# A change to a kernel

A Trainium2 kernel in raw Bass. Each change is traced through the code before it is run; then its result is given, and at the end why.

## The inputs

From the reference program:

~~~python
D_MODEL = 1024
BATCH = 1
SEQ = 256
DEPTH = 2
CHUNK = 64
N_A = DEPTH // 2
N_B = DEPTH - N_A
N_DENSE = (DEPTH + 1) // 2
N_MOE = DEPTH // 2
GMLP_CHUNK = 128
A_FFN = 6 * D_MODEL
A_HALF = A_FFN // 2
A_GROUPS = 8
A_GROUP_DIM = A_HALF // A_GROUPS
B_HEAD_DIM = 64
B_HEADS = D_MODEL // B_HEAD_DIM
Q_BLOCK = 128
D_FF = ((8 * D_MODEL // 3 + 255) // 256) * 256
N_EXPERTS = 8
TOP_K = 2
D_EXPERT = 7 * D_MODEL // 2
RMS_EPS = 1e-6
NEG_INF = -1e30
HEAD_DIM = 64
ROT_DIM = HEAD_DIM // 4
ROPE_THETA = 500000.0
DIL_GROUPS = ((128, 1), (512, 4), (2048, 16))
HEADS_PER_DIL_GROUP = 2
N_HEADS_A = len(DIL_GROUPS) * HEADS_PER_DIL_GROUP
N_HEADS_B = 6
N_HEADS_M = 4
MOBA_BLOCK = 256
MOBA_TOPK = 3
MOBA_Q_CHUNK = 32
N_MEM = 256
D_FF_2 = 4 * D_MODEL
N_BRANCH = 3
WIDTH_A = N_HEADS_A * HEAD_DIM
WIDTH_A_OUT = HEADS_PER_DIL_GROUP * HEAD_DIM
WIDTH_B = N_HEADS_B * HEAD_DIM
WIDTH_M = N_HEADS_M * HEAD_DIM
D_IN = 3 * WIDTH_A + 3 * WIDTH_B + WIDTH_M + N_BRANCH * D_MODEL
def setup_inputs(seed=0):
    out = dict(first_inputs(seed))
    for name, value in second_inputs(seed + 1).items():
        if name != "x":
            out[name + "_2"] = value
    return out
def setup_inputs(seed=0):
    import zlib
    import numpy as np
    out = dict(_drawn_inputs(seed))
    spreads = {}
    factors = {'a_v_norm_g': 3.173,
     'kv_norm_g': 8.0,
     'kv_b_f': 3.658,
     'k_norm_g': 3.925,
     'b_norm_g': 4.478,
     'q_norm_g': 8.0,
     'norm_mix_2': 3.945,
     'norm_mem_2': 8.0}
    for name, (base, spread) in spreads.items():
        noise = np.random.default_rng([zlib.crc32(name.encode()), seed]).standard_normal(out[name].shape)
        drawn = base * np.exp(spread * noise) if base else spread * noise
        out[name] = jnp.asarray(drawn.astype(out[name].dtype))
    for name, factor in factors.items():
        out[name] = (out[name] * factor).astype(out[name].dtype)
    return out
~~~

## The kernel

This version passes the check below. Parts that the changes do not touch are left out, as marked.

~~~python
import itertools
from contextlib import ExitStack
import concourse.bass as bass
from concourse import mybir
F32 = mybir.dt.float32
F32R = mybir.dt.float32r
BF16 = mybir.dt.bfloat16
I32 = mybir.dt.int32
U32 = mybir.dt.uint32
ALU = mybir.AluOpType
ACT = mybir.ActivationFunctionType
AX = mybir.AxisListType
P = 128
S = 256
NT = S // P
D = 1024
# ... lines 17 to 27 left out
HEADS = D // HD
N_EXP = 8
D_EXP = 3584
NS = D_EXP // BANK
SLOTS = P
# ... lines 33 to 41 left out
UNIT = 2048
# ... lines 43 to 57 left out
    two = lambda *k: [(*k, 0), (*k, 1)]
# ... lines 59 to 103 left out
    last = [None, None]
# ... lines 105 to 123 left out
NORMS = {k: n for n, k in enumerate(["A", "V", "F", "KV", "K", "Q", "M", "X", "Mem", "U"])}
LATE = {k: n for n, k in enumerate(["A", "F", "KV", "M", "X", "Mem", "U"])}
XRS = {k: n for n, k in enumerate(["O0", "Y0", "Y"])}
H_STAGE = {k: n for n, k in enumerate(["A", "F", "B", "X", "U"])}
# ... lines 128 to 133 left out
            keys += [("dn", g - 1, i) for i in range(2)]
    return keys + [("dn", N_STEP - 1, i) for i in range(2)]
EXPERT = expert_units()
# ... lines 137 to 143 stand in the diff
    out = []
    for t in range(NT):
        n = 8 // (t + 1)
# ... lines 147 to 185 left out
BESIDE1 = [[0, 1], [2], [3], [4], [6], [5], [7]]
AHEAD1 = [("bi", 2, 0), ("bi", 2, 1), ("bi", 2, 1), ("bi", 2, 1), ("bi", 3, 0), None, None]
# ... lines 188 to 194 stand in the diff
            return ctx.enter_context(nc.sbuf_tensor(name, shape, dt))
        def sem(name):
            return ctx.enter_context(nc.semaphore(name))
        def two_views(name, shape):
            offset = (nc.sbuf_base + 31) // 32 * 32
            rounded = sb(name + "_r", shape, F32R)
            return nc.alloc_sbuf_tensor_at(name, shape, F32, offset=offset), rounded
        raw = sb("raw", [P, RING, UNIT])
        w_hi = sb("w_hi", [P, RING, UNIT], F32R)
        w_lo = sb("w_lo", [P, RING, UNIT], F32R)
        h = sb("h", [P, NT, D])
        xr, xr_hi = two_views("xr", [P, NT, D])
        x_hi = sb("x_hi", [P, KC, S], F32R)
        x_lo = sb("x_lo", [P, KC, S], F32R)
        t_hi = sb("t_hi", [P, KC, S], F32R)
        t_lo = sb("t_lo", [P, KC, S], F32R)
        gu = sb("gu", [P, NT, BANK])
        pr = sb("pr", [P, NT, BANK])
        arena = sb("arena", [P, 6 * NT * D])
        qz, qzr = two_views("qz", [P, HEADS, S])
        kT, kTr = two_views("kT", [P, KC, S])
        cst = sb("cst", [P, N_CST])
        sml = sb("sml", [P, N_SML])
        identb = sb("identb", [P, P], BF16)
        maskb = sb("maskb", [P, N_MASK, P], BF16)
        wf2 = sb("wf2", [P, KC, 2 * HEADS], F32R)
        wr2 = wf2[:, :, 0:2 * N_EXP]
        ss = sb("ss", [P, NT])
        var = sb("var", [P, 2 * HEADS])
        sd = sb("sd", [P, 2 * HEADS])
        rs = sb("rs", [P, 2 * HEADS])
        rsn = sb("rsn", [P, len(LATE), NT])
        ssv = sb("ssv", [P, NT, NA])
        nmx = sb("nmx", [P, 2, 8])
        sums = sb("sums", [P, NT, HEADS])
# ... lines 230 to 235 stand in the diff
        iota8 = cst[:, C_IOTA:C_IOTA + N_EXP]
        ones = cst[:, C_ONES:C_ONES + P]
        ones2 = cst[:, C_ONES:C_ONES + S]
        mask_f = gu[:, :, :].rearrange("p t n -> p (t n)")[:, 0:N_MASK * P]
        def slab(n, width=NT * D, at=0):
            return arena[:, n * NT * D + at:n * NT * D + at + width]
        v_a = slab(0, NT * A_HALF).rearrange("p (t n) -> p t n", t=NT)
        gv_b = slab(3, A_HALF)
        wsT = slab(4, A_GROUPS * P, at=D).rearrange("p (g i) -> p g i", g=A_GROUPS)
        ws = slab(5, A_GROUPS * P).rearrange("p (g j) -> p g j", g=A_GROUPS)
        wsr = slab(5).rearrange("p (t g i) -> p t g i", t=NT, g=A_GROUPS)
        k_t = slab(0).rearrange("p (t n) -> p t n", t=NT)
        v_t = slab(1).rearrange("p (t n) -> p t n", t=NT)
        q_t = slab(2).rearrange("p (t n) -> p t n", t=NT)
        gate_t = slab(3).rearrange("p (t n) -> p t n", t=NT)
        sq_t = slab(4).rearrange("p (t n) -> p t n", t=NT)
        k_more = slab(5).rearrange("p (h n) -> p h n", h=KC)
        fz, fa, fe, ncum = [qz[:, i, :] for i in range(4)]
        wf = kT[:, 0, 0:KC * HEADS].rearrange("p (k n) -> p k n", k=KC)
        wr = kT[:, 1, 0:KC * N_EXP].rearrange("p (k n) -> p k n", k=KC)
        gq = slab(3, 1)
# ... lines 257 to 264 left out
        hg = slab(0).rearrange("p (t d) -> p t d", t=NT)
        gm_b = slab(1, D)
        lg = slab(1, NT * 8, at=D).rearrange("p (t n) -> p t n", t=NT)
        mx8 = slab(1, NT * 8, at=D + 16).rearrange("p (t n) -> p t n", t=NT)
        mi8 = slab(1, NT * 8, at=D + 32).bitcast(U32).rearrange("p (t n) -> p t n", t=NT)
        mif = slab(1, NT * 8, at=D + 48).rearrange("p (t n) -> p t n", t=NT)
        gw = slab(1, NT * 4, at=D + 64).rearrange("p (t n) -> p t n", t=NT)
        one1 = slab(1, NT * 8, at=D + 80).rearrange("p (t n) -> p t n", t=NT)
        chosen = slab(1, NT * 8, at=D + 96).rearrange("p (t n) -> p t n", t=NT)
        gate1 = slab(1, NT * 8, at=D + 112).rearrange("p (t n) -> p t n", t=NT)
        gate2 = slab(1, NT * 8, at=D + 128).rearrange("p (t n) -> p t n", t=NT)
        gates = slab(1, NT * 16, at=D + 144).rearrange("p (t n) -> p t n", t=NT)
        place = slab(1, NT * 16, at=D + 176).rearrange("p (t n) -> p t n", t=NT)
        most = slab(1, 2, at=D + 208)
        both_places = slab(1, NT * 8, at=D + 224).rearrange("p (t n) -> p t n", t=NT)
        first_place = slab(1, NT * 8, at=D + 240).rearrange("p (t n) -> p t n", t=NT)
        two_places = slab(1, NT * 2, at=D + 256).rearrange("p (t n) -> p t n", t=NT)
        in_last = slab(1, NT * 2, at=D + 260).rearrange("p (t n) -> p t n", t=NT)
# ... lines 283 to 289 stand in the diff
        gat = slab(3, NT * 3 * D).rearrange("p (t n) -> p t n", t=NT)
        rot = pr[:, :, :].rearrange("p t n -> p (t n)")[:, 0:768].rearrange("p (f g h r) -> p f g h r", f=4, g=2, h=12)
        gfin = slab(0, D)
        Y = ctx.enter_context(nc.psum_tensor("Y", [P, 4, BANK], F32))
# ... lines 294 to 304 left out
        def gathered(e):
            slot = e % 3
            if slot == 2:
                return t_hi[:, :, SLOTS:2 * SLOTS], t_lo[:, :, SLOTS:2 * SLOTS]
            tok = slice(slot * SLOTS, (slot + 1) * SLOTS)
# ... lines 310 to 312 left out
                return T[:, 3 - f, :]
            return Y[:, 3 - f % 2, :]
# ... lines 315 to 321 stand in the diff
            return 8 * m + 2 * f + half + 1
        def expert_tokens_no(e):
# ... lines 324 to 348 left out
        xr_split = sem("xr_split")
        s_mem = sem("s_mem")
        s_gfin = sem("s_gfin")
        s_zero = sem("s_zero")
# ... lines 353 to 371 left out
        h_done = sem("h_done")
# ... lines 373 to 430 left out
        e_disp = sem("e_disp")
        e_gath = sem("e_gath")
# ... lines 433 to 441 left out
        e_yhi = sem("e_yhi")
        y_zero = sem("y_zero")
# ... lines 444 to 449 stand in the diff
        y_added = sem("y_added")
        e_half = sem("e_half")
# ... lines 452 to 487 left out
        def h_no(stage, t, l=None):
            n = H_STAGE[stage] * NT + t + 1
            return n if l is None else l * (2 * NT) + n
# ... lines 491 to 511 left out
        def late(key, t):
            return rsn[:, LATE[key], t:t + 1]
# ... lines 514 to 548 left out
        def _(sp):
# ... lines 550 to 561 left out
            sp.sem_inc(e_lo, E_RAW)
            npass = sp.alloc_register("npass")
            with sp.Fori(0, npass) as ps:
                base = sp.snap(ps * N_EU)
# ... lines 566 to 573 left out
            units = sp.snap(passes * N_EU + (E_RAW - RING + 1))
            for l in range(DEPTH):
                for u in range(N_FIRST, N_FIRST + N_LAYER):
                    if l == 0 and u < N_FIRST + RING:
                        sp.wait_ge(e_lo, units + (u - N_FIRST))
                    if u == N_FIRST + RING:
                        sp.wait_ge(h_done, h_no("X", 1, l))
                        sp.dma_start(memr, mem.rearrange("b (t p) d -> p (b t) d", p=P)).then_inc(s_mem, 16)
                    sp.wait_ge(lo_ready, l * N_LAYER + (u + 1 - RING))
                    sp.dma_start(raw[:, unit_slot(u), :], w_layer[l, u - N_FIRST]).then_inc(loaded[unit_slot(u)], 16)
# ... lines 584 to 591 left out
        def _(pool):
# ... lines 593 to 597 left out
                pool.dma_start(gv_b[:, cols], gv_d[cols].partition_broadcast(P)).then_inc(s_gv[c], 16)
            pool.dma_start(mask_f, masks_d).then_inc(s_mask, 16)
            pool.dma_start(cst[:, P:N_CST], cst_d[:, P:N_CST]).then_inc(s_rest, 16)
# ... lines 601 to 606 stand in the diff
            pool.wait_ge(pv_done, item_no(N_I1 - 1))
            pool.dma_start(gm_b, gm_d.partition_broadcast(P)).then_inc(s_gm, 16)
            pool.wait_ge(s_gm, 16)
            for t in range(NT):
                pool.wait_ge(h_done, h_no("B", t))
                pool.tensor_tensor(hg[:, t, :], h[:, t, :], gm_b, ALU.mult).then_inc(hg_ready, 1)
            pool.wait_ge(hg_ready, NT)
            pool.memset(gm_b[0:1, :], 0.0).then_inc(y_zero, 1)
# ... lines 615 to 629 stand in the diff
            pool.memset(qz[:, :, :], 0.0).then_inc(s_zero, 1)
            for l in range(DEPTH):
                if l == DEPTH - 1:
                    pool.wait_ge(pv_done, item_no(N_I2 - 1, l))
                    pool.dma_start(gfin, gfin_d.partition_broadcast(P)).then_inc(s_gfin, 16)
                for t in range(NT):
                    pool.wait_ge(branch, pj_no(2, t, l))
                    pool.tensor_tensor(xr[:, t, :], gat[:, t, 0:D], gat[:, t, 2 * D:3 * D], ALU.add).then_inc(two_sums, 1)
            pool.wait_ge(s_gfin, 16)
            pool.wait_ge(h_done, h_no("X", 1, DEPTH))
            pool.tensor_tensor(gu[:, 0, :], h[:, 1, 0:BANK], gfin[:, 0:BANK], ALU.mult).then_inc(gated_half, 1)
        @block.scalar
        def _(act):
# ... lines 643 to 661 left out
            def split_rows(name, dest, gain, l=None, groups=4, start=0):
                for g in range(start, groups):
# ... lines 664 to 666 left out
                    if gain is None:
                        last = act.activation(dest[:, k0:k0 + 4, tok], T[:, b, :].rearrange("p (k n) -> p k n", k=4), ACT.Copy)
                    else:
                        for i in range(4):
                            last = act.activation(dest[:, k0 + i, tok], T[:, b, i * P:(i + 1) * P], ACT.Copy,
# ... lines 672 to 738 left out
            def split_o0(dest, l=None):
                for g in range(2):
                    act.wait_ge(o0_scaled, half_no(g, l))
                    act.activation(dest[:, chunks_of(g, l), 0:P], turned_rows(0, g, l), ACT.Copy).then_inc(o0_hi, 1)
# ... lines 743 to 746 left out
            def split_o1(dest, g, l=None):
                act.wait_ge(o1_scaled, half_no(g, l))
                act.activation(dest[:, chunks_of(g, l), P:S], turned_rows(1, g, l), ACT.Copy).then_inc(o1_hi, 1)
# ... lines 750 to 774 left out
            act.dma_start(ident, cst_d[:, C_ID:C_ID + P]).then_inc(s_const, 16)
# ... lines 776 to 790 left out
            root("A", NT)
            for c in range(NA):
                evac(("av", c), lambda t: v_a[:, t, c * BANK:(c + 1) * BANK], ACT.Gelu, pair(c), "A")
# ... lines 794 to 801 left out
            mlp("au", "ad", NA, 4, 2, ACT.Gelu, "A", beside=spatial)
# ... lines 803 to 808 left out
            def evac_part(key, banks):
                name, c = key
# ... lines 811 to 816 stand in the diff
            evac_part(QKVG[1], pair(1))
            act.wait_ge(f_z, 1)
# ... lines 819 to 824 left out
            def odd_heads(name, dest, g, gain):
                act.wait_ge(t_filled, filled((name, g)))
                act.activation(dest(g, 1), turned_heads(name, g, 1), ACT.Copy, scale=gain[HD:P, :]).then_inc(odd_done, 1)
# ... lines 828 to 843 left out
            def beside1(i):
                if i in (-1, 2):
                    evac_part(*{-1: (QKVG[5], pair(0)), 2: (QKVG[6], side)}[i])
                if i == 4:
                    act.wait_ge(bi_tile0, 1)
                    act.activation(gate_t[:, 0, BANK:2 * BANK], side[0], ACT.Sigmoid,
                                   scale=late("KV", 0)).then_inc(gate_tile0, 1)
# ... lines 851 to 855 left out
            act.activation(gate_t[:, 1, BANK:2 * BANK], side[1], ACT.Sigmoid, scale=late("KV", 1)).then_inc(proj_out, 1)
# ... lines 857 to 866 left out
            for t in range(NT):
                act.wait_ge(hg_ready, t + 1)
                act.activation(xr_hi[:, t, :], hg[:, t, :], ACT.Copy, scale=late("M", t)).then_inc(xr_rounded, 1)
# ... lines 870 to 872 left out
            act.activation(gw[:, :, 3:4], gw[:, :, 0:1], ACT.Sigmoid).then_inc(r_exp, 1)
            act.activation(sd[:, 10:11], ones[:, 0:1], ACT.Silu)
            act.wait_ge(unit_used, N_FIRST)
            act.sem_inc(e_used, RING)
            def gather_hi(m, f, half, n):
                act.wait_ge(e_gath, n)
                dest = gathered(2 * m + half)[0]
                act.activation(dest[:, 2 * f:2 * f + 2, :], turned_gather(m, f, half), ACT.Copy).then_inc(e_ghi, 1)
            def output(e):
                if e == 0:
                    act.wait_ge(y_added, ps + 1)
# ... lines 884 to 890 left out
                act.dma_start(y_rows[at:at + SLOTS, :], y_sb).then_inc(y_out, 16)
# ... lines 892 to 963 left out
            for l in range(DEPTH):
# ... lines 965 to 990 left out
                act.wait_ge(s_zero, 2)
# ... lines 992 to 1024 left out
        def _(dve):
# ... lines 1026 to 1031 left out
            def lo(u, l=None):
                s = unit_slot(u)
                dve.wait_ge(hi_ready, u + 1 if l is None else l * N_LAYER + (u + 1))
                dve.tensor_tensor(w_lo[:, s, :], raw[:, s, :], w_hi[:, s, :].bitcast(F32), ALU.subtract).then_inc(lo_ready, 1)
# ... lines 1036 to 1048 left out
            def row_factors(key, l=None):
                dve.tensor_scalar(var[:, 0:NT], ss[:, 0:NT], 1.0 / D, EPS, ALU.mult, ALU.add).then_inc(n_var, 1)
# ... lines 1051 to 1080 left out
            def split_o0(hi_d, lo_d, l=None):
# ... lines 1082 to 1085 left out
                for g in range(2):
                    dve.wait_ge(o0_hi, half_no(g, l))
                    k = chunks_of(g, l)
                    dve.tensor_tensor(lo_d[:, k, 0:P], turned_rows(0, g, l), hi_d[:, k, 0:P].bitcast(F32),
                                      ALU.subtract).then_inc(o0_done, 1)
# ... lines 1091 to 1101 left out
            def split_o1(hi_d, lo_d, g, l=None):
                dve.wait_ge(o1_hi, half_no(g, l))
                k = chunks_of(g, l)
                dve.tensor_tensor(lo_d[:, k, P:S], turned_rows(1, g, l), hi_d[:, k, P:S].bitcast(F32),
                                  ALU.subtract).then_inc(o1_done, 1)
# ... lines 1107 to 1133 left out
            def mlp_unturned(l):
# ... lines 1135 to 1139 left out
                for c in range(1, NU):
# ... lines 1141 to 1160 left out
                    for p in range(2):
                        dve.wait_ge(m_hi, unturned(c, p, l))
                        cols = hidden_columns(c % 2, p)
                        dve.tensor_tensor(t_lo[:, cols, :].rearrange("p k n -> p (k n)"), pr[:, p, :],
                                          t_hi[:, cols, :].rearrange("p k n -> p (k n)").bitcast(F32),
                                          ALU.subtract).then_inc(m_lo, 1)
                ahead(("md", NU - 2, 1), l)
            def split_hidden(key, chunks, l=None):
                buf = key[1] % 2
                for b in range(chunks // 2):
# ... lines 1171 to 1173 left out
                    dve.tensor_tensor(t_lo[:, sl, :].rearrange("p k n -> p (k n)"), T[:, T_BANK[k], :],
                                      t_hi[:, sl, :].rearrange("p k n -> p (k n)").bitcast(F32),
                                      ALU.subtract).then_inc(t_done, 1)
            def add_and_split(before, key, after, name, gain, l=None):
                ahead(before, l)
                dve.wait_ge(y_tile, sums_no(key[0], l))
                add_tile(0).then_inc(h_done, 1)
                split_rows(name, x_hi, x_lo, gain, l, groups=2)
                dve.wait_ge(unit_used, used(key, l))
                add_tile(1).then_inc(h_done, 1)
# ... lines 1184 to 1191 left out
            def after_h(stage, l=None):
                dve.wait_ge(h_done, h_no(stage, NT - 1, l))
# ... lines 1194 to 1227 left out
            for kc in range(KC):
                u, q = kc // 4, kc % 4
                dve.wait_ge(na_hi, kc + 1)
                dve.scalar_tensor_tensor(x_lo[:, kc, :], T[:, kc % 2, q // 2 * S:(q // 2 + 1) * S],
                                         sml[:, G_A + kc:G_A + kc + 1], x_hi[:, kc, :].bitcast(F32),
                                         ALU.mult, ALU.subtract).then_inc(na_lo if q < 2 else t_done, 1)
                dve.wait_ge(*((part_hi, 3 * u + q + 1) if q < 3 else (hi_ready, u + 1)))
                dve.tensor_tensor(w_lo[:, u, quarter(q)], raw[:, u, quarter(q)], w_hi[:, u, quarter(q)].bitcast(F32),
                                  ALU.subtract).then_inc(part_lo if q < 3 else lo_ready, 1)
# ... lines 1237 to 1264 left out
            dve.tensor_copy(identb[:, :], ident).then_inc(s_bf, 1)
# ... lines 1266 to 1269 left out
            dve.tensor_scalar(var[:, 0:NT], ss[:, :], 1.0 / A_HALF, EPS, ALU.mult, ALU.add).then_inc(n_var, 1)
# ... lines 1271 to 1275 left out
            for j in range(0, NT * A_GROUPS, 2):
                t, g = j // A_GROUPS, j % A_GROUPS
                dve.wait_ge(t_filled, filled(("sp", j)))
                dve.tensor_scalar(v_a[:, t, g * A_GD:(g + 1) * A_GD], spatial_bank(j),
                                  sml[:, G_BT + g:G_BT + g + 1], None, ALU.add).then_inc(sp_v, 1)
            dve.wait_ge(sp_v, A_GROUPS * NT // 2)
            dve.wait_ge(sp_a, A_GROUPS * NT // 2)
            dve.sem_inc(t_done, NT * A_GROUPS)
# ... lines 1284 to 1299 left out
            dve.tensor_tensor(wf2[:, :, HEADS:2 * HEADS], wf, wf2[:, :, 0:HEADS].bitcast(F32),
                              ALU.subtract).then_inc(f_wf, 1)
            def head_norm(rows, key, after):
# ... lines 1303 to 1307 left out
                dve.tensor_scalar(var[:, :], var[:, :], 1.0 / HD, EPS, ALU.mult, ALU.add).then_inc(n_var, 1)
# ... lines 1309 to 1330 left out
            dve.tensor_tensor(wr2[:, :, N_EXP:2 * N_EXP], wr, wr2[:, :, 0:N_EXP].bitcast(F32),
                              ALU.subtract).then_inc(r_wr, 1)
            dve.wait_ge(f_e, 1)
            dve.tensor_scalar(fa[0:HEADS, :], fe[0:HEADS, :], 1.0, None, ALU.add).then_inc(f_z, 1)
# ... lines 1335 to 1338 left out
            dve.tensor_tensor_scan(ncum[0:HEADS, :], ones2[0:HEADS, :], fa[0:HEADS, :], 0.0, ALU.mult, ALU.subtract).then_inc(ncum_ready, 1)
            def even_heads(name, dest, g, gain):
                dve.wait_ge(t_filled, filled((name, g)))
                dve.tensor_scalar(dest(g, 0), turned_heads(name, g, 0), gain[0:HD, :], None, ALU.mult).then_inc(t_done, 1)
# ... lines 1343 to 1364 left out
            def lo_part(u, n):
                s = unit_slot(u)
                half = slice(n * UNIT // 2, (n + 1) * UNIT // 2)
# ... lines 1368 to 1397 left out
            add_tile(0).then_inc(h_done, 1)
            def squares(t):
                dve.wait_ge(h_done, h_no("B", t))
# ... lines 1401 to 1405 left out
            add_tile(1).then_inc(h_done, 1)
# ... lines 1407 to 1411 left out
            dve.wait_ge(rs_ready, rs_no("M"))
# ... lines 1413 to 1428 left out
            for t in range(NT):
                last = dve.scalar_tensor_tensor(gw[:, t, 0:1], mx8[:, t, 1:2], mx8[:, t, 0:1], late("M", t),
                                                ALU.subtract, ALU.mult)
            last.then_inc(r_diff, 1)
            def dispatch(m):
                for t in range(NT):
                    for half in range(2):
                        e = 2 * m + half
                        last = dve.tensor_scalar(disp[m % 2][:, t, half * SLOTS:(half + 1) * SLOTS], iota,
                                                 place[:, t, e:e + 1], None, ALU.is_equal)
                last.then_inc(e_disp, 1)
            def row_remainder(t):
                dve.wait_ge(xr_rounded, t + 1)
                dve.scalar_tensor_tensor(xr_lo[:, t, :], hg[:, t, :], late("M", t), xr_hi[:, t, :].bitcast(F32),
                                         ALU.mult, ALU.subtract).then_inc(xr_split, 1)
# ... lines 1444 to 1446 left out
            order(dve.scalar_tensor_tensor(place[:, :, 0:N_EXP], U[:, :, 16:16 + N_EXP], 1.0, chosen, ALU.add, ALU.mult))
            order(dve.tensor_scalar(place[:, :, 0:N_EXP], place[:, :, 0:N_EXP], -1.0, None, ALU.add))
            dispatch(0)
            row_remainder(1)
            order(dve.tensor_reduce(most[:, 0:1], U[:, 0, 32:32 + N_EXP], AX.X, ALU.max))
            order(dve.tensor_scalar(most[:, 1:2], most[:, 0:1], SLOTS + 0.5, 1.0, ALU.is_gt, ALU.add))
            dve.tensor_copy(npass_i[:, :], most[:, 1:2]).then_inc(r_done, 1)
            def gate_table(g0):
                dve.wait_ge(r_exp, 1)
                for t in range(NT):
                    dve.tensor_scalar(gate1[:, t, :], iota8, mif[:, t, 0:1], gw[:, t, 2:3], ALU.is_equal, ALU.mult)
                    last = dve.tensor_scalar(gate2[:, t, :], iota8, mif[:, t, 1:2], gw[:, t, 3:4], ALU.is_equal, ALU.mult)
                last.then_inc(g_step, 1)
                dve.wait_ge(g_step, g0 + 1)
                dve.tensor_tensor(gates[:, :, 0:N_EXP], gate1, gate2, ALU.add).then_inc(g_step, 1)
                dve.wait_ge(g_step, g0 + 2)
            def gather_lo(m, f, half, n):
                dve.wait_ge(e_ghi, n)
                rounded, dest = gathered(2 * m + half)
                k = slice(2 * f, 2 * f + 2)
                dve.tensor_tensor(dest[:, k, :], turned_gather(m, f, half), rounded[:, k, :].bitcast(F32),
                                  ALU.subtract).then_inc(e_glo, 1)
            def add_gated(e, j, bank):
                hs = h[:, j // 2, j % 2 * BANK:(j % 2 + 1) * BANK]
                return dve.scalar_tensor_tensor(hs, bank, gates[:, j // 2, e:e + 1], hs, ALU.mult, ALU.add)
            passed = [0]
            def in_pass(ins):
# ... lines 1474 to 1502 stand in the diff
                places = place[:, :, 0:N_EXP]
                dve.tensor_scalar(places, places, -float(SLOTS), None, ALU.add).then_inc(e_pass, 1)
                dve.wait_ge(e_pass, ps + 1)
                dispatch(0)
            dve.sem_inc(y_added, 1)
            npass = dve.alloc_register("npass")
            with dve.Fori(0, npass) as ps:
                back0 = dve.snap(ps * (16 * 2 * NT))
                y_step0 = dve.snap(ps * Y_STEPS)
                base = dve.snap(ps * N_EU)
                step0 = dve.snap(ps * N_STEP)
                gath0 = dve.snap(ps * (4 * N_EXP))
                k = 0
                def e_lo_next():
# ... lines 1517 to 1519 left out
                    dve.tensor_tensor(w_lo[:, s, :], e_raw(k), w_hi[:, s, :].bitcast(F32), ALU.subtract).then_inc(e_lo, 1)
# ... lines 1521 to 1531 left out
                        gather_lo(0, f, 1, gath0 + gathered_no(0, f, 1))
                for g in range(N_STEP):
# ... lines 1534 to 1541 stand in the diff
                    if g == 1:
                        e_ahead(EU["up", 1, 1])
                        second_expert((2,))
# ... lines 1545 to 1549 left out
                    if e == N_EXP - 1 and (s, 0) in add_places:
                        add_row(add_places.index((s, 0)))
# ... lines 1552 to 1556 left out
                    sl = slice(4 * (g % 2), 4 * (g % 2) + 4)
                    dve.tensor_tensor(t_lo[:, sl, 0:SLOTS], T[:, g % 2, :].rearrange("p (k n) -> p k n", k=4),
                                      t_hi[:, sl, 0:SLOTS].bitcast(F32), ALU.subtract).then_inc(e_tlo, 1)
# ... lines 1560 to 1565 stand in the diff
                        dve.wait_ge(r_done, 1)
                        dve.reg_load(npass, npass_i[0:1, 0:1])
                        passes = dve.value_load(npass_i[0:1, 0:1], min_val=1, max_val=2)
                    if e == N_EXP - 1 and (s, 1) in add_places:
                        add_row(add_places.index((s, 1)))
                    if (e, s) == (N_EXP - 1, turn_step):
                        dve.wait_ge(e_turn, ps + 1)
                        dve.tensor_copy(comb, Y[:, 2, 0:S]).then_inc(e_comb, 1)
                    for f in FILLS[s] if e % 2 == 1 and e + 1 < N_EXP else ():
                        m = (e + 1) // 2
                        for half in range(2):
                            gather_lo(m, f, half, gath0 + gathered_no(m, f, 1))
                    if g == N_STEP - 2:
                        dve.wait_ge(e_comb, ps + 2)
# ... lines 1580 to 1582 left out
            for b in range(2):
                c = slice(b * BANK, (b + 1) * BANK)
                dve.wait_ge(e_last_hi, b + 1)
                dve.tensor_tensor(ye_lo[:, c], Y[:, b, :], ye_hi[:, c].bitcast(F32), ALU.subtract).then_inc(e_last, 1)
            for l in range(DEPTH):
# ... lines 1588 to 1601 left out
                add_last(0).then_inc(h_done, 1)
                if l == 0:
                    add_last(1).then_inc(h_done, 1)
                split_rows("nX", x_hi, x_lo, layer_gain(l, 0), l, groups=2)
                if l > 0:
                    dve.wait_ge(unit_used, l * N_LAYER + N_FIRST)
                    add_last(1).then_inc(h_done, 1)
# ... lines 1609 to 1640 left out
                dve.wait_ge(s_zero, 2)
# ... lines 1642 to 1685 left out
                def all_branches(t):
# ... lines 1687 to 1689 left out
                    dve.tensor_tensor(xr[:, t, :], xr[:, t, :], gat[:, t, D:2 * D], ALU.add).then_inc(xr_ready, 1)
# ... lines 1691 to 1702 left out
                for n, signal in enumerate((wo_half, lo_ready)):
                    half = slice(n * UNIT // 2, (n + 1) * UNIT // 2)
                    dve.tensor_tensor(w_lo[:, s, half], raw[:, s, half], w_hi[:, s, half].bitcast(F32),
                                      ALU.subtract).then_inc(signal, 1)
# ... lines 1707 to 1714 left out
            add_tile(0).then_inc(h_done, 1)
            dve.wait_ge(h_done, h_no("X", 0, DEPTH))
            order(dve.scalar_tensor_tensor(xr[:, 0, :], h[:, 0, :], 1.0, h[:, 0, :], ALU.mult, ALU.mult, accum_out=ss[:, 0:1]))
            dve.tensor_scalar(var[:, 0:1], ss[:, 0:1], 1.0 / D, EPS, ALU.mult, ALU.add).then_inc(n_var, 1)
# ... lines 1719 to 1722 left out
            for n in range(2):
# ... lines 1724 to 1728 left out
                dve.tensor_tensor(h[:, 1, c], h[:, 1, c], Y[:, NT + n, :], ALU.add).then_inc(h_done, 1)
                dve.wait_ge(h_done, h_no("X", 1, DEPTH) + n)
# ... lines 1731 to 1734 left out
            dve.scalar_tensor_tensor(var[:, 1:2], ss[:, 1:2], 1.0 / D, ss[:, 0:1], ALU.mult, ALU.add).then_inc(n_var, 1)
# ... lines 1736 to 1741 left out
        def _(pe):
# ... lines 1743 to 1769 left out
            def h_tile(stage, l=None):
                return lambda t: pe.wait_ge(h_done, h_no(stage, t, l))
# ... lines 1772 to 1999 left out
            def softmax(items, value, beside, l=None):
                def logits(i):
# ... lines 2002 to 2008 left out
                    def add(n, width, rows, keys, last):
# ... lines 2010 to 2172 left out
            pe.wait_ge(s_zero, 1)
# ... lines 2174 to 2202 left out
            pe.wait_ge(xr_split, 1)
            def gather(m, f):
                for i in range(2):
                    bank = gather_bank(m, f)[:, i * 2 * SLOTS:(i + 1) * 2 * SLOTS]
                    c = slice((2 * f + i) * P, (2 * f + i + 1) * P)
                    for t in range(NT):
                        pe.matmul(bank, xr_hi[:, t, c], disp[m % 2][:, t, :], start=t == 0, stop=False)
                        if (m, f, i, t) == (0, 0, 0, 1):
                            keep_warm(2, U[:, 1, :])
# ... lines 2212 to 2217 stand in the diff
                pe.matmul(bank, comb[:, t * P:(t + 1) * P], ye_hi[:, c], start=True, stop=False)
# ... lines 2219 to 2225 stand in the diff
                gath0 = pe.snap(ps * (4 * N_EXP))
                pe.wait_ge(e_disp, disp0 + 1)
                pe.wait_ge(e_comb, ps + 1)
                for f in range(4):
                    gather(0, f)
# ... lines 2231 to 2248 left out
                def e_down(g, units):
# ... lines 2250 to 2253 left out
                    for i in units:
# ... lines 2255 to 2257 left out
                        for q in range(2):
                            c = 4 * (g % 2) + 2 * i + q
                            for n in range(2):
                                w = slice(q * D + n * BANK, q * D + (n + 1) * BANK)
                                last = products(Y[:, n, :], t_hi[:, c, 0:SLOTS], t_lo[:, c, 0:SLOTS], w_hi[:, r, w], w_lo[:, r, w],
                                                s == 0 and i == 0 and q == 0, s == NS - 1 and i == 1 and q == 1)
                        last.then_inc(e_used, 1)
                def e_down_last():
                    g = N_STEP - 1
                    pe.wait_ge(e_tlo, step0 + N_STEP)
                    for i in range(2):
# ... lines 2269 to 2271 left out
                        for n in range(2):
                            for q in range(2):
                                c = 4 * (g % 2) + 2 * i + q
                                w = slice(q * D + n * BANK, q * D + (n + 1) * BANK)
                                last = products(Y[:, n, :], t_hi[:, c, 0:SLOTS], t_lo[:, c, 0:SLOTS], w_hi[:, r, w], w_lo[:, r, w],
# ... lines 2277 to 2280 left out
                for g in range(N_STEP):
                    e, s = g // NS, g % NS
                    e_up(g)
# ... lines 2284 to 2289 stand in the diff
                        last.then_inc(e_turn, 1)
# ... lines 2291 to 2300 stand in the diff
                    for q in range(4):
                        last = pe.transpose(T[:, g % 2, q * P:(q + 1) * P], pr[:, 0, q * P:(q + 1) * P], ident)
# ... lines 2303 to 2316 left out
            for l in range(DEPTH):
# ... lines 2318 to 2370 left out
                y_rows = lambda t, l=l: pe.wait_ge(xr_ready, xr_no(("Y0", "Y")[t], l))
# ... lines 2372 to 2456 left out
def kernel(**inputs):
# ... lines 2458 to 2463 left out
    for at, name in ((G_A, "a_norm_g"), (G_F, "f_norm_g"), (G_KV, "kv_norm_g"), (G_B, "b_norm_g"), (G_M, "m_norm_g")):
# ... lines 2465 to 2475 left out
    arrays = {"x": a["x"], "mem": a["mem_2"], "cst": cst, "masks": masks, "sml": sml, "gv": a["a_v_norm_g"].reshape(-1), "gm": a["m_norm_g"].reshape(-1),
              "gfin": a["norm_final_2"], "a_w_spatial": a["a_w_spatial"],
              "kv_f": np.ascontiguousarray(a["kv_w"][:, 2 * D:]), "m_w_router": a["m_w_router"],
              "w_first": first, "w_expert": expert, "w_layer": layer}
    nc = bacc.Bacc("TRN2", target_bir_lowering=False, num_devices=1)
    args, feeds = [], {}
    for name, v in arrays.items():
        feeds[f"in_{name}"] = v
# ... lines 2484 to 2488 stand in the diff
~~~

## The check

Each version is built for the chip and then run in the instruction-level simulator with its race detector on. The run must end, and the outputs must be finite and agree with the reference within bounds. A version can fail by a data race, a semaphore race, a deadlock, NaN or inf, wrong values, a read of memory that it has not written, or a refusal by the build. The simulator fills memory that was never written with NaN and refuses most reads of bytes that still belong to an earlier tile.

## Change 1, to the kernel above

~~~diff
--- before.py
+++ after.py
@@ -137,7 +137,7 @@
 N_EU = len(EXPERT)
 EU = {k: n for n, k in enumerate(EXPERT)}
 assert N_EU % RING == 0 and N_EU % E_RAW == 0
-Y_STEPS = 9
+Y_STEPS = 14
 FILLS = [(), (), (), (0,), (1,), (2, 3), ()]
 CAUSAL, NEAR, D4, D4OFF, D16, D16OFF = range(N_MASK)
 def items_first():
@@ -188,7 +188,7 @@
 BESIDE2 = [[6, 7], [8, 9], [10, 11], [12, 13], [14, 15], [16, 17], [18, 19], [20], [21]]
 N_I1, N_I2 = len(ITEMS1), len(ITEMS2)
 def program(nc, x, mem, cst_d, masks_d, sml_d, gv_d, gm_d, gfin_d, a_w_spatial, kv_f, m_w_router, w_first, w_expert,
-            w_layer, y_rows, out):
+            w_layer, y_rows, x_rows, out):
     ctx = ExitStack()
     with ctx:
         def sb(name, shape, dt=F32):
@@ -230,6 +230,7 @@
         rsum = sb("rsum", [P, NT, HEADS])
         npass_i = sb("npass_i", [P, 1], I32)
         y_at = sb("y_at", [P, 2 * NT], I32)
+        x_at = sb("x_at", [P, 2 * NT], I32)
         ident = cst[:, C_ID:C_ID + P]
         tri = cst[:, C_TRI:C_TRI + P]
         iota = cst[:, C_IOTA:C_IOTA + P]
@@ -283,7 +284,7 @@
         served = slab(1, NT * 2, at=D + 264).rearrange("p (t n) -> p t n", t=NT)
         row_of = slab(1, NT * 2, at=D + 268).rearrange("p (t n) -> p t n", t=NT)
         y_sb = qz[:, 5:9, :].rearrange("p k n -> p (k n)")
-        y_got = [slab(0, D), slab(0, D, at=D), slab(1, D), qz[:, 9:13, :].rearrange("p k n -> p (k n)")]
+        rows_in = [slab(1, D), qz[:, 9:13, :].rearrange("p k n -> p (k n)")]
         qkv = slab(0, NT * 3 * D).rearrange("p (t n) -> p t n", t=NT)
         km = qkv[:, :, NQ * BANK:NQ * BANK + 2 * W_M]
         memr = slab(3).rearrange("p (t n) -> p t n", t=NT)
@@ -315,7 +316,7 @@
         def turned_gather(m, f, half):
             return gather_bank(m, f).rearrange("p (i c) -> p i c", i=2)[:, :, half * SLOTS:(half + 1) * SLOTS]
         turn_step = 3
-        add_places = [(3, 0), (4, 0), (4, 1), (5, 0)]
+        add_places = [(2, 1), (3, 0), (4, 1), (5, 0)]
         def gathered_no(m, f, half):
             if m == 0:
                 return 8 - f if half else f + 1
@@ -444,6 +445,14 @@
         y_cleared = sem("y_cleared")
         y_out = sem("y_out")
         y_index = sem("y_index")
+        y_taken = sem("y_taken")
+        x_cleared = sem("x_cleared")
+        x_zero = sem("x_zero")
+        x_scaled = sem("x_scaled")
+        x_index = sem("x_index")
+        x_found = sem("x_found")
+        x_out = sem("x_out")
+        x_in = sem("x_in")
         y_found = sem("y_found")
         y_step = sem("y_step")
         y_back = sem("y_back")
@@ -601,6 +610,12 @@
             pool.dma_start(wf, kv_f.rearrange("(kc p) n -> p kc n", p=P)).then_inc(s_wf, 16)
             pool.dma_start(wr, m_w_router[0].rearrange("(kc p) n -> p kc n", p=P)).then_inc(s_wr, 16)
             pool.memset(qz[HD:HD + 1, :, :], 1.0).then_inc(s_zero, 1)
+            pool.wait_ge(h_done, h_no("A", 1))
+            pool.memset(slab(0, D), 0.0).then_inc(x_zero, 1)
+            pool.wait_ge(x_zero, 1)
+            for e in range(N_EXP):
+                pool.dma_start(x_rows[e * SLOTS:(e + 1) * SLOTS, :], slab(0, D)).then_inc(x_cleared, 16)
+                pool.wait_ge(x_cleared, 16 * (e + 1))
             pool.wait_ge(ncum_ready, 1)
             pool.dma_start(kT[HD:HD + 1, :, :], ncum[0:KC, :]).then_inc(s_ncum, 16)
             pool.dma_start(k_more[HD:HD + 1, :, :], ncum[KC:HEADS, :]).then_inc(s_ncum, 16)
@@ -615,15 +630,39 @@
             pool.wait_ge(y_zero, 1)
             pool.dma_start(y_rows[N_EXP * SLOTS:N_EXP * SLOTS + 1, :], gm_b[0:1, :]).then_inc(y_cleared, 16)
             pool.wait_ge(y_cleared, 16)
+            pool.wait_ge(xr_split, NT)
+            for t in range(NT):
+                pool.tensor_scalar(hg[:, t, :], hg[:, t, :], late("M", t), None, ALU.mult).then_inc(x_scaled, 1)
+            pool.wait_ge(x_scaled, NT)
             npass = pool.alloc_register("npass")
             with pool.Fori(0, npass) as ps:
                 written = pool.snap(ps * (16 * N_EXP))
+                scattered = pool.snap(ps * (16 * 2 * NT))
+                turned = pool.snap(ps * (2 * N_EXP))
+                pool.wait_ge(x_index, ps + 1)
+                pool.sem_inc(x_found, 1)
+                for n in range(2 * NT):
+                    pool.indirect_dma_start(x_rows[:, :], bass.IndirectOffsetOnAxis(x_at[:, n:n + 1].bitcast(U32), 0),
+                                            hg[:, n // 2, :], None).then_inc(x_out, 16)
+                pool.wait_ge(x_out, scattered + 16 * 2 * NT)
+                pool.wait_ge(y_added, ps + 1)
+                for m in range(1, N_EXP // 2):
+                    if m > 1:
+                        pool.wait_ge(e_gath, turned + 4 * m)
+                    pool.sem_inc(x_found, 1)
+                    for half in range(2):
+                        at = (2 * m + half) * SLOTS
+                        pool.dma_start(rows_in[half], x_rows[at:at + SLOTS, :]).then_inc(x_in, 16)
+                pool.wait_ge(e_gath, turned + 2 * N_EXP)
                 pool.wait_ge(y_index, ps + 1)
                 pool.wait_ge(y_out, written + 16 * N_EXP)
-                pool.sem_inc(y_found, 1)
-                for n in range(2 * NT):
-                    pool.indirect_dma_start(y_got[n], None, y_rows[:, :], bass.IndirectOffsetOnAxis(
-                        y_at[:, n:n + 1].bitcast(U32), 0)).then_inc(y_back, 16)
+                for n in range(2):
+                    if n == 1:
+                        pool.wait_ge(y_taken, ps + 1)
+                    pool.sem_inc(y_found, 1)
+                    for t in range(NT):
+                        pool.indirect_dma_start(rows_in[t], None, y_rows[:, :], bass.IndirectOffsetOnAxis(
+                            y_at[:, 2 * t + n:2 * t + n + 1].bitcast(U32), 0)).then_inc(y_back, 16)
                 pool.wait_ge(r_done, 1)
                 pool.reg_load(npass, npass_i[0:1, 0:1])
             pool.wait_ge(h_done, h_no("X", 1, 0))
@@ -811,6 +850,7 @@
                 dest = {"kv": (k_t, v_t), "bi": (q_t, gate_t)}[name][c // 2]
                 evac(key, lambda t: dest[:, t, c % 2 * BANK:(c % 2 + 1) * BANK],
                      ACT.Sigmoid if name == "bi" and c >= 2 else ACT.Copy, banks, "KV")
+            act.wait_ge(x_cleared, 16 * N_EXP)
             evac_part(QKVG[0], pair(0))
             ahead(("kv", 1, 0))
             split_rows("nB", t_hi, gains(G_B), groups=2)
@@ -1474,29 +1514,34 @@
                 passed[0] += 1
                 ins.then_inc(y_step, 1)
                 dve.wait_ge(y_step, y_step0 + passed[0])
-            def find_rows():
+            def table_rows(places, dest):
+                dve.tensor_scalar(served, places, -0.5, None, ALU.is_gt)
+                in_pass(dve.scalar_tensor_tensor(row_of, mif[:, :, 0:2], float(SLOTS), places, ALU.mult, ALU.add))
+                in_pass(dve.scalar_tensor_tensor(served, places, SLOTS - 0.5, served, ALU.is_gt, ALU.subtract))
+                in_pass(dve.scalar_tensor_tensor(row_of, row_of, float(-N_EXP * SLOTS), served, ALU.add, ALU.mult))
+                in_pass(dve.tensor_scalar(row_of, row_of, -1.0, float(N_EXP * SLOTS), ALU.mult, ALU.add))
+                return dve.tensor_copy(dest[:, :], row_of.rearrange("p t n -> p (t n)"))
+            def find_places():
                 places = place[:, :, 0:N_EXP]
                 dve.tensor_tensor(both_places, chosen, places, ALU.mult)
                 in_pass(dve.tensor_tensor(first_place, one1, places, ALU.mult))
                 dve.tensor_reduce(two_places[:, :, 0], first_place, AX.X, ALU.add)
-                dve.tensor_scalar(in_last, mif[:, :, 0:2], float(N_EXP - 1), float(SLOTS), ALU.is_equal, ALU.mult)
                 in_pass(dve.tensor_reduce(two_places[:, :, 1], both_places, AX.X, ALU.add))
                 in_pass(dve.tensor_tensor(two_places[:, :, 1], two_places[:, :, 1], two_places[:, :, 0], ALU.subtract))
-                in_pass(dve.tensor_tensor(two_places, two_places, in_last, ALU.add))
-                dve.tensor_scalar(served, two_places, -0.5, None, ALU.is_gt)
-                in_pass(dve.scalar_tensor_tensor(row_of, mif[:, :, 0:2], float(SLOTS), two_places, ALU.mult, ALU.add))
-                in_pass(dve.scalar_tensor_tensor(served, two_places, SLOTS - 0.5, served, ALU.is_gt, ALU.subtract))
-                in_pass(dve.scalar_tensor_tensor(row_of, row_of, float(-N_EXP * SLOTS), served, ALU.add, ALU.mult))
-                in_pass(dve.tensor_scalar(row_of, row_of, -1.0, float(N_EXP * SLOTS), ALU.mult, ALU.add))
-                dve.tensor_copy(y_at[:, :], row_of.rearrange("p t n -> p (t n)")).then_inc(y_index, 1)
+                table_rows(two_places, x_at).then_inc(x_index, 1)
+            def find_rows():
+                in_pass(dve.tensor_scalar(in_last, mif[:, :, 0:2], float(N_EXP - 1), float(SLOTS), ALU.is_equal, ALU.mult))
+                in_pass(dve.tensor_tensor(in_last, two_places, in_last, ALU.add))
+                table_rows(in_last, y_at).then_inc(y_index, 1)
             def add_row(i):
                 n, t = i // NT, i % NT
-                if i == 0:
-                    dve.wait_ge(y_back, back0 + 16 * 2 * NT)
-                last = dve.scalar_tensor_tensor(h[:, t, :], y_got[2 * t + n], gw[:, t, 2 + n:3 + n], h[:, t, :],
+                if t == 0:
+                    dve.wait_ge(y_back, back0 + 16 * NT * (n + 1))
+                last = dve.scalar_tensor_tensor(h[:, t, :], rows_in[t], gw[:, t, 2 + n:3 + n], h[:, t, :],
                                                 ALU.mult, ALU.add)
                 if (n, t) == (0, NT - 1):
                     in_pass(last)
+                    dve.sem_inc(y_taken, 1)
                 if (n, t) == (1, NT - 1):
                     last.then_inc(y_added, 1)
             def next_pass():
@@ -1534,8 +1579,8 @@
                     e, s = g // NS, g % NS
                     if s == 1 and e >= 1:
                         e_ahead(EU["up", g, 0])
-                    if s == 0 and e % 2 == 1 and e + 1 < N_EXP:
-                        dispatch((e + 1) // 2)
+                    if (e, s) == (N_EXP - 3, 0):
+                        dispatch(N_EXP // 2 - 1)
                     if g == 0:
                         e_ahead(EU["up", 0, 2])
                         second_expert((3,))
@@ -1560,6 +1605,8 @@
                     if g == 2:
                         second_expert((1, 0))
                         gate_table(ps * 2)
+                    if (e, s) == (0, 5):
+                        find_places()
                     if (e, s) == (N_EXP - 2, 3):
                         find_rows()
                     if g == NS - 1:
@@ -2212,6 +2259,12 @@
                             pe.wait_ge(xr_split, NT)
                         last = pe.matmul(bank, xr_lo[:, t, c], disp[m % 2][:, t, :], start=False, stop=t == NT - 1)
                 last.then_inc(e_gath, 1)
+            def turn_gathered(m, f):
+                for i in range(2):
+                    for half in range(2):
+                        c = slice((2 * f + i) * P, (2 * f + i + 1) * P)
+                        last = pe.transpose(turned_gather(m, f, half)[:, i, :], rows_in[half][:, c], ident)
+                last.then_inc(e_gath, 1)
             def put_back(j, bank):
                 t, n = j // 2, j % 2
                 c = slice(n * BANK, (n + 1) * BANK)
@@ -2219,7 +2272,8 @@
                 pe.matmul(bank, comb[:, t * P:(t + 1) * P], ye_lo[:, c], start=False, stop=True).then_inc(e_scat, 1)
             npass = pe.alloc_register("npass")
             with pe.Fori(0, npass) as ps:
-                disp0 = pe.snap(ps * (N_EXP // 2))
+                disp0 = pe.snap(ps * 2)
+                in0 = pe.snap(ps * (16 * (N_EXP - 2)))
                 n0 = pe.snap(ps * N_EXP)
                 base = pe.snap(ps * N_EU)
                 step0 = pe.snap(ps * N_STEP)
@@ -2284,6 +2338,7 @@
                     if g >= 1:
                         e_down(g - 1, (0,))
                     if (e, s) == (N_EXP - 1, turn_step):
+                        pe.wait_ge(e_disp, disp0 + 2)
                         for t in range(NT):
                             c = slice(e % 2 * SLOTS, (e % 2 + 1) * SLOTS)
                             last = pe.transpose(Y[:, 2, t * P:(t + 1) * P], disp[e // 2 % 2][:, t, c].bitcast(F32), ident)
@@ -2291,10 +2346,10 @@
                     for f in FILLS[s] if e % 2 == 1 and e + 1 < N_EXP else ():
                         m = (e + 1) // 2
                         if f == 0:
-                            pe.wait_ge(e_disp, disp0 + (m + 1))
+                            pe.wait_ge(x_in, in0 + 32 * m)
                         elif f >= 2:
                             pe.wait_ge(e_glo, gath0 + gathered_no(m, f - 2, 1))
-                        gather(m, f)
+                        turn_gathered(m, f)
                     if g < 2:
                         pe.wait_ge(e_glo, gath0 + gathered_no(0, 3 - g, 1))
                     pe.wait_ge(e_hid, step0 + (g + 1))
@@ -2484,5 +2539,6 @@
         args.append(nc.dram_tensor(f"in_{name}", v.shape, mybir.dt.from_np(v.dtype), kind="ExternalInput").ap())
     out = nc.dram_tensor("out", (1, S, D), F32, kind="ExternalOutput").ap()
     y_rows = nc.dram_tensor("y_rows", (N_EXP * SLOTS + 1, D), F32).ap()
-    program(nc, *args, y_rows, out)
+    x_rows = nc.dram_tensor("x_rows", (N_EXP * SLOTS + 1, D), F32).ap()
+    program(nc, *args, y_rows, x_rows, out)
     return run_bass_kernel_spmd(nc, [feeds], core_ids=[0]).results[0]["out"]
~~~

### Trace

1. The hunks, in order.
- `Y_STEPS` 9 to 14.
- New DRAM table `x_rows` (1025 rows), new SBUF `x_at` [P, 4] I32.
- `y_got` is replaced by `rows_in` = slab(1, D) and `qz[:, 9:13, :]`.
- `add_places` becomes (2,1), (3,0), (4,1), (5,0).
- Eight new semaphores.
- Pool zeroes slab(0, D) and copies it to rows 0 to 1023 of `x_rows` (`x_zero`, `x_cleared`).
- Pool scales `hg` in place (`x_scaled`). In the loop it issues four scatters into `x_rows` (`x_out`), six loads into `rows_in` (`x_in`) and the gather of `y_rows` in two halves (`y_taken`).
- ACT waits on `x_cleared` before `evac_part(QKVG[0], ...)`.
- DVE gets `table_rows` and `find_places`, `add_row` reads `rows_in`, and `dispatch` in the loop runs, apart from the one in `next_pass`, only for m = 3.
- PE: `turn_gathered` replaces `gather` for m >= 1; `disp0`, `in0` and an `e_disp` wait change.

2. Does `Y_STEPS` match? `find_places` has 3 `in_pass` calls plus 4 in `table_rows`, 7. `find_rows` has 2 plus 4, 6. `add_row` has 1. The total is 14, which equals the constant. The old code gives 1+1+1+1+4+1 = 9, equal to the old constant, so the counting holds.

3. The zeroing of slab(0, D). These bytes are first `v_a`, later `k_t`. The memset follows `pool.wait_ge(h_done, h_no("A", 1))`, the end of the stage that uses `v_a`. Each clearing DMA is awaited before the next, so `x_cleared` takes 16, 32, ... 128 with one DMA in flight. ACT's first write of `k_t` sits behind `act.wait_ge(x_cleared, 16 * N_EXP)`. Row 1024 of `x_rows` is not cleared, but the loads read `at:at + SLOTS` with `at` from 256 to 896, so it is never read.

4. The in-place scaling of `hg`. Its readers are ACT (`xr_hi`, then `xr_rounded`) and DVE `row_remainder` (waits `xr_rounded`, increments `xr_split`). `pool.wait_ge(xr_split, NT)` covers both. Whether the router reads `hg` is in left-out lines. The scatters follow `pool.wait_ge(x_scaled, NT)`.

5. `e_gath` counts. The increment in `gather` is one per call in the printed lines, and `turn_gathered` copies it, which would give 16 per pass. `gathered_no(m, f, half)`, for m >= 1 equal to 8m + 2f + half + 1, and `gath0` = 32 per pass count `e_ghi`/`e_glo`, one per half. The pool uses `turned` = 16 per pass, `4 * m` and 16, in agreement with one per call. Loads for m = 2 wait for 8 (all four transposes of m = 1), m = 3 for 12, and the `y_rows` gather for 16. The overwrites of `rows_in` are therefore behind PE's reads. The value that ACT passes to `gather_hi` is left out and unchanged.

6. `x_in` counts. Two DMAs per m, 32 each round; PE waits `in0 + 32 * m` with `in0` = 96 per pass: 32, 64, 96, then 128 in pass 1. Can a later round fill an earlier count? Round m + 1 is issued only after `e_gath` reaches 4(m + 1), which lies behind PE's wait for round m. For the next pass, `x_index` comes from DVE after the pass ends. Closed.

7. `y_back`, `y_taken`, `y_added`. n = 0 loads two tiles, DVE waits `back0 + 32`; n = 1 is issued after `y_taken`, which DVE increments after `in_pass(last)` has waited for the second add, so the wait for `back0 + 64` is exact. The first add (t = 0) has no increment of its own, but the vector queue is strict FIFO and the later add has completed. The m = 1 load of pass 1 waits `y_added >= 2`, the last add of pass 0; in pass 0 the value 1 comes from `dve.sem_inc(y_added, 1)`.

8. Deadlock at the earlier place (2, 1)? `add_row(0)` at e = 7, s = 2 needs `y_out` = 128 per pass, as before, where it was needed at (3, 0). ACT's calls of `output(e)` are left out, so the step at which the eighth increment comes cannot be checked. PE's new wait `e_disp >= disp0 + 2` is met by `dispatch(3)` at e = 5: counts 1, 2 in pass 0, then 3 from `next_pass` and 4. `disp[1]` is what e = 7 reads (`7 // 2 % 2` = 1).

9. The indices of the scatter. `place` = (U + 1) * chosen - 1, at least 0 for a chosen expert. In `table_rows`, `served` = (place > 127.5) - (place > -0.5), that is -1 for places 0 to 127 and 0 otherwise. `row_of` = -((128e + place - 1024) * served) + 1024, that is 128e + place when served and 1024 otherwise. Served rows are distinct over all four scatters, since a place is unique within an expert. Every unserved choice goes to row 1024.

10. Does any choice go unserved? There are 512 choices over 8 experts, mean 64. If no expert exceeds 128, `npass` is 1, all rows are distinct and row 1024 is never written. If one exceeds 128, pass 0 sends the overflow to row 1024, and in pass 1 `place` drops by 128, so nearly all of the 512 indices become 1024. The four `indirect_dma_start` calls are issued back to back with no wait between them, and each names `x_rows[:, :]` as destination. The Trainium skill, "DMA: Bandwidth & Descriptors", states that scatter indices must be unique within one DMA and that nothing orders DMAs across the engines. With two passes, four unordered DMAs write row 1024: a write-write race in DRAM, harmless in value, as the row is never read. With one pass the actual rows are disjoint, though the declared destinations overlap fully. The routing counts cannot be formed from the printed lines. The inputs scale `b_norm_g`, `kv_norm_g` and `q_norm_g` strongly, which enlarges a component of `h` that tokens may share and could skew the router, but no number follows from that.

11. Remaining places. Empty slots read zeros in pass 0 and stale finite rows in pass 1; their outputs are not selected. The scatter of pass 1 follows the loads of pass 0 through `e_gath >= 16`. `x_at` is rewritten in pass 1 only after the pool has passed `x_out`, via the `y_back` chain. `served` and `row_of` are reused by `find_rows` many awaited steps after the copy to `x_at`. The fp32 transposes write the same [2 x 256] layout of the bank as `gather`, at column i * 256 + half * 128. `rows_in[0]` is `gm_b`, whose last DMA read is closed by `y_cleared`.

12. Weighing. Counts, waits and layouts close. No fault is certain on every input. The riskiest new access is the group of four scatters into `x_rows`, ordered against readers by `pool.wait_ge(x_out, scattered + 16 * 2 * NT)` but not against each other; `pool.sem_inc(x_found, 1)` orders nothing among them. They collide only on row 1024 and only when an expert overflows. The in-flight loads `rows_in` and the timing of step 8 are lesser risks. With a mean load of 64 against 128 slots, one pass is the likelier case, and the forecast is a pass, with a data race on row 1024 as the alternative.

Verdict before the run: it passes the check (chance of passing: 57 in 100).

### Result

The version failed with a data race.

~~~text
RaceCondition: Serialization hazard (Pool instruction with Q7 core 0 writing SBUF partitions 64-79 then Pool instruction with Q7 core 4 writing SBUF partitions 64-79): the earlier instruction is Pool instruction #16 and engine Pool is only synchronized with Pool instructions through #4 when the current instruction issues; two Q7 cores both reading, or both writing, the same 16 SBUF partitions at the same time can corrupt data and hang the Pool engine (seen on trn2 hardware). Make the Pool engine wait for the earlier instruction's completion before it issues the current one.
Earlier instruction:
I-1895 :  PL Memset out=[dt.float32@qz_50_set+262144:[[4096, 1], [1, 4096]]] mode=Const constant=1065353216  update:S[s_zero]++1
Current instruction:
I-1897 :  PL Memset wait:S[h_done]>=2 out=[dt.float32@arena_set:[[12288, 128], [1, 1024]]] mode=Const constant=0  update:S[x_zero]++1
~~~

## Trying a fix

The message names two consecutive Pool memsets: #16, `qz[HD:HD+1, :, :]` with update `s_zero`, and the added `slab(0, D)` one, waiting `h_done>=2` and updating `x_zero`. Q7 cores are counted from the operand's start partition, so core 0 of the first works on partitions 64-79, while in the 128-partition memset those belong to core 4. `h_done` orders nothing after #16: the Pool queue is synchronized with its own instructions only through #4. The added memset of `slab(0, D)` set this off. A repair must make Pool wait for #16's completion; `s_zero` reaches 1 exactly then, and its next increment comes from a later Pool memset. The other added Pool compute, the two `hg` scalings, follows a wait on `y_zero`, starts at partition 0 both times and is closed by `x_scaled`.

~~~diff
--- before.py
+++ after.py
@@ -612,4 +612,5 @@
             pool.memset(qz[HD:HD + 1, :, :], 1.0).then_inc(s_zero, 1)
             pool.wait_ge(h_done, h_no("A", 1))
+            pool.wait_ge(s_zero, 1)
             pool.memset(slab(0, D), 0.0).then_inc(x_zero, 1)
             pool.wait_ge(x_zero, 1)
~~~

The wait makes the first memset complete before any core starts the second. No count changes, and no deadlock can arise, since the awaited increment is Pool's own earlier one. The main remaining risk was hidden by the first fault: the four scatters into `x_rows` are in flight together and may be reported as a write race, either on row 1024 or because each declares the whole table. That risk weighs about as much as a pass. Chance of passing: 56 in 100.

The patched version passed the check.

The run confirms that waiting on `s_zero` ends the reported hazard and that no count or deadlock fault lay behind it; the patched version was not run on a chip. The write race that the forecast weighed for the four scatters was not reported. The patch cures the fault, and no part of the change is undone.

## Why change 1 failed

The deciding rule is the checker's: two Q7 cores must not both write, or both read, the same 16 partitions at once, whatever bytes they touch. The Trainium skill, "GPSIMD Engine Reference", states that consecutive Pool instructions are no barrier between cores. Before the change the `qz` memset was followed by DMAs, and the next printed Pool compute instruction lay behind `pv_done` and `s_gm`, likely downstream of `pe.wait_ge(s_zero, 1)`. The corruption and hangs are reported for trn2; this kernel was not run on a chip.

The trace in hindsight. Step 3 is incomplete; what it says of the bytes holds. It checked slab(0, D) against other users of those bytes and accepted "The memset follows `pool.wait_ge(h_done, h_no("A", 1))`". It never looked at the Pool neighbour printed in the same hunk and never asked whether Pool writes to disjoint tensors need a wait. The partition ranges and the missing wait stand in the code; condemning them needs the checker's core rule.

Step 12's "Counts, waits and layouts close" was false, since a wait was missing. Its "No fault is certain on every input" was false too, since the two memsets and the missing wait do not depend on the inputs. Its alternative, a data race, named the right kind of failure at the wrong place. The four scatters of step 10 stand unchanged in the patched version, so they raised no race in that simulator run; repeated writes to row 1024 under overflow remain unsettled for the chip. Step 7's FIFO argument for the first add also stands unchanged in the patched version and was not faulted there. The counts 14, 16, 96 and 32 recount correctly.

To carry over. When a Pool compute instruction is inserted, count the Q7 cores from the start partition of each operand, in it and in the Pool compute instructions around it that may still be running, even in another tensor. Where two different cores would both read or both write the same 16 partitions, or one reads what the other wrote, check that Pool has waited for the earlier instruction's completion before it issues the later one. Operands that start at the same partition give the same partitions to the same core.
